# A change to a kernel

A Trainium2 kernel in Tile. Each change is traced through the code before it is run; then its result is given, and at the end why.

## The inputs

From the reference program:

~~~python
D_MODEL = 1024
BATCH = 1
SEQ = 1024
DEPTH = 2
GRID_W = 64
HEAD_DIM = 64
BLOCK = 128
A_HEADS = 8
A_KV = 2
B_HEADS = 8
B_KV = 2
WINDOW = 128
C_HEADS = 16
NA_ROWS = 8
NA_COLS = 16
MEM_LEN = 256
M_HEADS = 4
M_HEAD_DIM = 128
MEM_W = M_HEADS * M_HEAD_DIM
REL_BUCKETS = 32
REL_MAX_DIST = 128
ROPE_THETA = 10000.0
EPS = 1e-6
MIX_EVEN = A_HEADS * HEAD_DIM + B_HEADS * HEAD_DIM + MEM_W
MIX_ODD = C_HEADS * HEAD_DIM + MEM_W
SPLIT_EVEN = [A_HEADS * HEAD_DIM, A_KV * HEAD_DIM, A_KV * HEAD_DIM,
              B_HEADS * HEAD_DIM, B_KV * HEAD_DIM, B_KV * HEAD_DIM,
              MEM_W, MIX_EVEN]
SPLIT_ODD = [C_HEADS * HEAD_DIM, C_HEADS * HEAD_DIM, C_HEADS * HEAD_DIM,
             MEM_W, MIX_ODD]
IN_EVEN = sum(SPLIT_EVEN)
IN_ODD = sum(SPLIT_ODD)
N_EVEN = (DEPTH + 1) // 2
N_ODD = DEPTH // 2
kernel_name = "hybrid_grid_encoder_block"
_drawn_inputs = setup_inputs
def setup_inputs(seed: int = 0) -> dict:
    key = jax.random.key(seed)
    ks = jax.random.split(key, 16)
    f32 = jnp.float32
    nrm = lambda k, shp: jax.random.normal(k, shp, dtype=f32)
    return {
        "x": nrm(ks[0], (BATCH, SEQ, D_MODEL)),
        "mem": nrm(ks[1], (BATCH, MEM_LEN, D_MODEL)),
        "norm_gain": 1.0 + 0.05 * nrm(ks[2], (DEPTH, D_MODEL)),
        "mem_norm_gain": 1.0 + 0.05 * nrm(ks[3], (D_MODEL,)),
        "w_in_even": nrm(ks[4], (N_EVEN, D_MODEL, IN_EVEN)) * D_MODEL ** -0.5,
        "w_out_even": nrm(ks[5], (N_EVEN, MIX_EVEN, D_MODEL)) * MIX_EVEN ** -0.5,
        "q_norm_a": 1.0 + 0.05 * nrm(ks[6], (N_EVEN, HEAD_DIM)),
        "k_norm_a": 1.0 + 0.05 * nrm(ks[7], (N_EVEN, HEAD_DIM)),
        "sink_b": 0.5 * nrm(ks[8], (N_EVEN, B_HEADS)),
        "rel_bias": 0.5 * nrm(ks[9], (REL_BUCKETS, B_HEADS)),
        "w_in_odd": nrm(ks[10], (N_ODD, D_MODEL, IN_ODD)) * D_MODEL ** -0.5,
        "w_out_odd": nrm(ks[11], (N_ODD, MIX_ODD, D_MODEL)) * MIX_ODD ** -0.5,
        "rpb_c": 0.5 * nrm(ks[12], (N_ODD, C_HEADS, 2 * NA_ROWS - 1, 2 * NA_COLS - 1)),
        "w_mem_kv": nrm(ks[13], (DEPTH, D_MODEL, 2 * MEM_W)) * D_MODEL ** -0.5,
        "final_norm_gain": 1.0 + 0.05 * nrm(ks[14], (D_MODEL,)),
    }
def setup_inputs(seed=0):
    import zlib
    import numpy as np
    out = dict(_drawn_inputs(seed))
    spreads = {}
    factors = {'norm_gain': 5.645,
     'mem_norm_gain': 8.0,
     'q_norm_a': 8.0,
     'k_norm_a': 8.0,
     'sink_b': 8.0,
     'rel_bias': 3.356}
    for name, (base, spread) in spreads.items():
        noise = np.random.default_rng([zlib.crc32(name.encode()), seed]).standard_normal(out[name].shape)
        drawn = base * np.exp(spread * noise) if base else spread * noise
        out[name] = __import__('jax').numpy.asarray(drawn.astype(out[name].dtype))
    for name, factor in factors.items():
        out[name] = (out[name] * factor).astype(out[name].dtype)
    return out
~~~

## The kernel

This version passes the check below. Parts that the changes do not touch are left out, as marked.

~~~python
from collections import deque
from contextlib import ExitStack, contextmanager, nullcontext
import concourse.bass as bass
import concourse.tile as tile
import numpy as np
from concourse import mybir
F32 = mybir.dt.float32
F32R = mybir.dt.float32r
I32 = mybir.dt.int32
AF = mybir.ActivationFunctionType
OP = mybir.AluOpType
AX = mybir.AxisListType
PSUM = bass.MemoryType.PSUM
DRAM = bass.MemoryType.DRAM
T = 1024
D = 1024
KT = 8
MEM = 256
# ... lines 19 to 25 stand in the diff
    "prep": dict(w=40),
    "l0": dict(sink=300, score=20, exp=60, part=150, close=120),
    "out0": dict(w=300),
    "front": dict(w=100, norm=300, sink=20, evict=500),
    "l1": dict(first=300, sink=300, evict=300, exp=200, flip=-20, part=200, pv=-60, close=60),
    "out1": dict(sink=150),
}
ROWS = (8, 9, 10, 11, 0, 1, 2, 3, 4, 5, 6, 7)
OUT = (dict(y=(("q", "q", "k", "k", "va"), ("q", "q", "k", "k", "v"), ("H",) * 6, ("H",) * 6, ("q", "q", "k", "k", "va"),
               ("q", "q", "k", "k", "v"), ("q", "q", "k", "k", "va")),
            c=(("P", "P"), ("P", "P"), ("P", "P"), ("yb", "yb"))),
       dict(y=(("P", "P", "q", "q", "v"), ("k", "k", "k", "k", "q", "q"), ("H",) * 6, ("H",) * 6, ("P", "P", "q", "q", "v"),
               ("k", "k", "k", "k", "q", "q"), ("H",) * 6),
            c=(("H", "H"), ("H", "H"), ("mk", "sg"), ("yb", "yb"))))
# ... lines 40 to 45 left out
class Trunk:
    def __init__(self, tc, io):
        self.tc = tc
        self.nc = tc.nc
        self.io = io
# ... lines 51 to 55 left out
        self.later, self.waiting, self.copies = None, deque(), deque([], 8)
        self.pe, self.ready, self.due = self.nc.tensor, {}, 0
    def ahead(self, kind):
        n = self.offset.get(kind)
        return self.tc.high_priority(n) if n else nullcontext()
# ... lines 61 to 63 left out
    def st(self, tag, shape, dtype=F32, bufs=None, pool=None):
        tag = self.alias.get(tag, tag)
        pool = pool or self.pools.get(tag) or self.ph
        return pool.tile(list(shape), dtype, name=self.name(tag), tag=tag, bufs=bufs or self.bufs.get(tag, 1))
    def ps(self, tag, shape=(128, 512)):
        return self.pp.tile(list(shape), F32, name=self.name(tag), tag="p_" + tag, bufs=self.bufs["p_" + tag])
# ... lines 70 to 72 left out
    def phase(self, name, wsplit, side="left", **bufs):
        self.bufs = bufs
        self.wsplit = wsplit
        self.offset = AHEAD[name]
        with self.tc.tile_pool(name=name, bufs=1, reuse_waits="tile", side=side) as self.ph, \
                self.tc.tile_pool(name=name + "_ps", bufs=1, space=PSUM, reuse_waits="tile") as self.pp:
            yield
    def copy(self, out, in_, scale=1.0):
        return self.nc.scalar.activation(out, in_, AF.Copy, scale=scale)
# ... lines 82 to 84 left out
    def flip(self, outs_ins):
        for o, i in outs_ins:
            self.turned = self.fence = self.pe.transpose(o, i, self.ident)
# ... lines 88 to 108 left out
    def project(self, w, nts, moving, cols, sinks, units=tuple(range(KT // UNIT)), acc=None, now=None):
        nc = self.nc
        acc = acc or [[self.ps("pj") for _ in cols] for _ in nts]
        now = now or units
# ... lines 113 to 126 left out
    def tokens(self, w, nt, sink, natural=False):
# ... lines 128 to 133 left out
        cols = [(0, 512), (512, 512)]
        steps = self.token_steps(w, nt, moving, cols, sink)
# ... lines 136 to 140 left out
    def put_off(self):
        self.later = deque()
        yield
        self.waiting += self.later
        self.later = None
    def lazily(self, call, then=lambda r: None):
        def run():
            self.later = deque()
            r = call()
            steps, self.later = self.later, None
            for t in steps:
                yield from t
            then(r)
        self.waiting.append(run())
    def pull(self, n=None):
        while self.waiting and n != 0:
            with self.tc.issue_after(self.fence.ins) if n else nullcontext():
                if next(self.waiting[0], self) is self:
                    self.waiting.popleft()
                elif n:
                    n -= 1
    def units(self, w, nt):
        return [self.wunit(w[nt, :, u * UNIT * 128:(u + 1) * UNIT * 128]) for u in range(KT // UNIT)]
    def token_steps(self, w, nt, moving, cols, sink):
        ws = self.ready.pop(nt, None) or self.units(w, nt)
        for c, n in cols:
            a = self.ps("pj")
            for kt in range(KT):
                h, l = ws[kt // UNIT]
                mh, ml = moving(kt, c, n)
                with self.ahead("proj"):
                    for i, (s, m) in enumerate(((h, mh), (h, ml), (l, mh))):
                        self.pe.matmul(a[:, :n], s[:, kt % UNIT, :], m, start=(kt == 0 and i == 0),
                                         stop=(kt == KT - 1 and i == 2))
                if kt < KT - 1:
                    yield 3 * n
            with self.ahead("sink"):
                sink(a, c, n)
            yield 3 * n
# ... lines 180 to 186 left out
        for _ in range(3):
# ... lines 188 to 192 left out
        acc = None
# ... lines 194 to 201 left out
    def rstd_cols(self, parts, count, nb, rsqrt=None):
        nc = self.nc
        ss = self.ps("pv")
# ... lines 205 to 211 left out
    def rows_of(self, cols, nb, bank="tr"):
# ... lines 213 to 222 left out
        vt = self.st("vt", [128, 512])
# ... lines 224 to 235 left out
    def q_pair(self, w, nt, natural=False):
        nc = self.nc
        q0, q1 = (self.st("q", [128, T], F32R) for _ in range(2))
        def sink(p, c, n):
            a, b = (self.columns(t, c, n, natural) for t in (q0, q1))
            if natural:
                vt = self.st("vt", [128, 512])
                nc.vector.scalar_tensor_tensor(vt, p, 0.125, self.rows[:, c:c + n], op0=OP.mult, op1=OP.mult)
                vt = vt.rearrange("p (b r c) -> p b r c", r=16, c=8)
                self.copy(a[0:64], vt[0:64])
                self.copy(b[64:128], vt[64:128])
                nc.vector.tensor_tensor(a[64:128], vt[0:64], a[0:64], op=OP.subtract)
                nc.vector.tensor_tensor(b[0:64], vt[64:128], b[64:128], op=OP.subtract)
                return
            self.copy(a[0:64], p[0:64], 0.125)
            self.copy(b[64:128], p[64:128], 0.125)
            nc.vector.scalar_tensor_tensor(a[64:128], p[0:64], 0.125, a[0:64], op0=OP.mult, op1=OP.subtract)
            nc.vector.scalar_tensor_tensor(b[0:64], p[64:128], 0.125, b[64:128], op0=OP.mult, op1=OP.subtract)
        self.tokens(w, nt, sink)
# ... lines 255 to 262 stand in the diff
            for i in range(2):
                s = slice(64 * i, 64 * i + 64)
                h, l = (self.columns(t[i], c, n, natural) for t in (kh, kl))
                self.copy(h[s], p[s])
                nc.vector.tensor_tensor(l[s], p[s], h[s], op=OP.subtract)
            if c + n < T:
                return
            for i in range(2):
                s, o = slice(64 * i, 64 * i + 64), slice(64 - 64 * i, 128 - 64 * i)
# ... lines 272 to 278 stand in the diff
        return v
    def v_sink(self, natural):
        nc = self.nc
        v = self.st("v", [128, 8, 2, 128], F32R)
        def sink(p, c, n):
            vt = self.with_rstd(p, c, n, natural)
            if vt is p:
                vt = self.st("vt", [128, 512])
                self.copy(vt, p)
            q = self.ps("pj")
            self.flip((q[:, b * 128:(b + 1) * 128], vt[:, b * 128:(b + 1) * 128]) for b in range(4))
            o = v[:, c // 128:c // 128 + 4, :, :]
            qv = q.rearrange("p (b h d) -> p b h d", b=4, h=2)
            self.copy(o[:, :, :, 0:64], qv)
            nc.vector.tensor_tensor(o[:, :, :, 64:128], qv, o[:, :, :, 0:64], op=OP.subtract)
        return sink, v
    def values_of_two(self, w, vd, tag, bank, out, pieces=1, low=None):
# ... lines 296 to 308 left out
        for b in range(0, 8, 2):
# ... lines 310 to 327 left out
            yield 3072
    def gate(self, w, nt, tag="sg"):
        nc = self.nc
        sg = self.st(tag, [128, T])
        def sink(p, c, n):
            p = self.with_rstd(p, c, n)
            nc.scalar.activation(sg[:, c:c + n], p[:, :n], AF.Tanh, scale=0.5)
# ... lines 335 to 340 stand in the diff
        two = lambda t: t.rearrange("p (a n) -> p a n", a=2)
        with self.ahead("gate"):
            nc.vector.tensor_tensor(y, y, sg, op=OP.mult)
            if other is None:
                nc.gpsimd.tensor_tensor(sg[:, first], y[:, first], y[:, second], op=OP.subtract)
                h, l = sg.bitcast(F32R)[:, second], y.bitcast(F32R)[:, second]
                self.copy(h, y[:, second])
# ... lines 348 to 358 left out
    def gated_rows(self, sg, nt, y, yd):
        k = ROWS.index(nt)
        self.gated(sg, y, yd[k], yd[k - 6] if k >= 6 else None)
    def p_parts(self, tr, n):
        nc = self.nc
        ph = self.st("ph", [128, 512], F32R)
        pl = self.st("pl", [128, 512], F32R)
        with self.ahead("part"):
            self.copies.append(self.copy(ph[:, :n], tr[:, :n]))
            nc.vector.tensor_tensor(pl[:, :n], tr[:, :n], ph[:, :n], op=OP.subtract)
        return ph[:, :n], pl[:, :n]
# ... lines 370 to 399 left out
        ps = [self.ps("pj") for _ in range(2)]
        for kt in range(KT):
# ... lines 402 to 417 left out
    def mem_q(self, w, nt, tag="q"):
# ... lines 419 to 423 left out
        def sink(p, c, n):
            self.split(qh[:, c:c + n], ql[:, c:c + n], p[:, :n])
# ... lines 426 to 430 left out
        kh, kl = kv[:, 0, :], kv[:, 1, :]
# ... lines 432 to 454 left out
            o = self.ps("pv")
# ... lines 456 to 462 left out
    def mem_norm(self, pt, st, i=0, nb=4):
# ... lines 464 to 467 left out
    def mem_flips(self, pt, c):
        tr = self.ps("tr")
        with self.ahead("flip"):
            self.flip((tr[:, b * 128:(b + 1) * 128], pt[:, b, c * 128:(c + 1) * 128]) for b in range(4))
        return self.p_parts(tr, 512)
    def mem_pv(self, o, kv, c, parts):
        vh, vl = (kv[:, i, :].rearrange("p (c d) -> p c d", c=2)[:, c, :] for i in (2, 3))
        ph, pl = parts
# ... lines 476 to 482 stand in the diff
        nc.sync.dma_start(bias, self.io["band"][h0:h0 + 2].rearrange("h p k -> p h k"))
        for g in range(4):
            st = self.tiny(24)
            nm, sm, es, r, d = (st[:, 4 * j:4 * j + 4] for j in range(1, 6))
            pts = []
            o = self.ps("pv")
            ov = o.rearrange("p (h b q) -> p h b q", h=2, b=2)
            spans = []
            for b in range(2):
                blk = 2 * g + b
                lo, hi = max(0, blk - 1), min(8, blk + 2)
# ... lines 494 to 508 left out
            with self.ahead("exp"):
# ... lines 510 to 513 left out
                for b in range(2):
                    n = spans[b][2]
                    for i in range(2):
                        j = 2 * b + i
                        nc.scalar.activation(pts[b][:, i, :n], pts[b][:, i, :n], AF.Exp, bias=nm[:, j:j + 1],
                                             accum_out=sm[:, j:j + 1])
                nc.vector.tensor_tensor(r, sm, es, op=OP.add)
                nc.vector.reciprocal(r, r)
                for b in range(2):
# ... lines 523 to 531 stand in the diff
                tr = self.ps("tr")
                with self.ahead("flip"):
                    self.flip((tr[:, e * 256 + i * 128:e * 256 + (i + 1) * 128],
                               pts[b][:, i, (c - spans[b][0]) * 128:(c - spans[b][0] + 1) * 128])
                              for e, (b, c) in enumerate(two) for i in range(2))
                parts = self.p_parts(tr, 256 * len(two))
                self.pull(pulls)
# ... lines 539 to 554 left out
        nc, io = self.nc, self.io
# ... lines 556 to 582 left out
        part = self.st("xp", [128, 4, 2])[:, :n]
# ... lines 584 to 588 left out
        nc.vector.tensor_reduce(v, part, axis=AX.X, op=OP.add)
# ... lines 590 to 619 left out
        for kt in range(KT):
# ... lines 621 to 632 left out
        cg, sg = tables
# ... lines 634 to 659 left out
        p = self.ps("tr")[:, :n * 128]
# ... lines 661 to 698 left out
        nc, tc, io = self.nc, self.tc, self.io
        def quarter(q, parts, kps=range(4)):
# ... lines 701 to 729 left out
        units = []
# ... lines 731 to 767 left out
    def load(self, tag, src, shape=(128, T)):
        t = self.st(tag, shape, F32R)
        self.nc.sync.dma_start(t.bitcast(F32), src)
        return t
    def global_pair(self, qs, ks, v, kv, y, side):
        nc = self.nc
        kh, kl = ks
        pts = {}
        def scores(i, g, b):
            qb = qs[i][:, (2 * g + b) * 128:(2 * g + b + 1) * 128]
            s = self.ps("sa", (128, T))
            with self.ahead("score"):
                for c in range(0, T, 512):
                    nc.tensor.matmul(s[:, c:c + 512], qb, kh[:, c:c + 512], start=True, stop=False)
                    self.fence = nc.tensor.matmul(s[:, c:c + 512], qb, kl[:, c:c + 512], start=False, stop=True)
            st = self.tiny()
            pt = self.st("P", [128, T])
            with self.ahead("exp"):
                nc.vector.tensor_reduce(st[:, 0:1], s, axis=AX.X, op=OP.max, negate=True)
                nc.scalar.activation(pt, s, AF.Exp, bias=st[:, 0:1], accum_out=st[:, 1:2])
                nc.vector.reciprocal(st[:, 2:3], st[:, 1:2])
                self.normal = nc.gpsimd.tensor_scalar(pt, pt, st[:, 2:3], 0.5, op0=OP.mult, op1=OP.mult)
            pts[i, g, b] = pt
        todo = [(i, g, b) for i in range(2) for g in range(4) for b in range(2)]
        for _ in range(2):
            scores(*todo.pop(0))
            self.pull(4)
        for i in range(2):
            for g in range(4):
# ... lines 797 to 799 left out
                o = self.ps("pv")
                for c in range(0, 8, 2):
                    if c in (0, 4) and todo:
                        scores(*todo.pop(0))
                    tr = self.ps("tr")
# ... lines 805 to 809 left out
                    with self.ahead("pv"):
                        for k in range(2):
                            for part in parts:
                                nc.tensor.matmul(o[:, :256], v[:, c + k, kv, :], part[:, k * 256:(k + 1) * 256],
                                                 start=(c + k == 0 and part is parts[0]),
                                                 stop=(c + k == 7 and part is parts[1]))
                bt = self.st("bt", [64, 512])
                with self.ahead("close"):
                    self.copy(bt[:, :256], o[64:128, :256])
                    nc.vector.tensor_tensor(y[64 * i:64 * i + 64, g * 256:(g + 1) * 256], o[0:64, :256], bt[:, :256],
                                            op=OP.add)
    def near_bias(self, h):
# ... lines 822 to 892 stand in the diff
            if tag in ("v", "va"):
                t = self.st(tag, [128, 2, 2, 512], dtype)
                tiles += [t[:, 0], t[:, 1]]
            elif tag == "H":
                tiles.append(self.st(tag, [128, 2, 512], dtype, 16, self.hp))
# ... lines 898 to 900 left out
    def y_parts(self, yd, tags, kind):
        nc = self.nc
        parts = []
# ... lines 904 to 920 left out
        ready = deque()
        def load(i, u):
            t = self.st(tag, [128, 4, n])
            ts = [t[:, 0:2, :], t[:, 2:4, :]]
            for t, nt in zip(ts, (4 + i, i)):
                nc.sync.dma_start(t, w[nt].rearrange("p (j n) -> p j n", j=2)[:, :, u * n:u * n + n])
            ready.append((sd[i][:, :, u * n:u * n + n], ts))
# ... lines 928 to 951 left out
    def begin_out(self, w, first, banks, n=1):
        nc = self.nc
        for i in range(n):
            p = self.ps("pj")
            banks.append(p)
            for u in range(2):
                with self.ahead("w"):
                    raw = self.st("wraw", [128, UNIT * 128], pool=self.base, bufs=4)[:, :384]
                    nc.sync.dma_start(raw, w[i][:, u * 384:u * 384 + 384])
# ... lines 961 to 969 stand in the diff
        cut = [slice(u * 384, u * 384 + 384) for u in range(2)]
        def weights(i, kind):
            src = sd[i][:, "3124".index(kind[1]), :] if kind[0] == "s" else w[i if kind[1] == "1" else 4 + i][:, 768 * (kind[2] == "2"):]
# ... lines 973 to 977 left out
        def product(y, bank, ws, start, cols=slice(0, 512), ks=range(6)):
# ... lines 979 to 997 left out
        at = lambda c, i: c[i // 2][:, i % 2, :]
# ... lines 999 to 1035 left out
        fence = None
# ... lines 1037 to 1068 left out
        at = [xs[k // 2][:, k % 2, :] for k in range(KT)]
# ... lines 1070 to 1072 left out
        ss, rows = [self.ps("pv")[:, :2] for _ in range(2)], {}
# ... lines 1074 to 1108 left out
        cols = [slice(256 * h, 256 * h + 256) for h in range(2)]
# ... lines 1110 to 1120 left out
        first = root(0)
# ... lines 1122 to 1135 left out
    def front(self, w, pairs, order, values, plan, x1, squares, dests):
# ... lines 1137 to 1190 left out
        def end(nt, c, p, e=v):
            kind, dst = dests(nt)
            c = slice(512 * c, 512 * c + 512)
            if kind == "gate":
                t = self.st("vt", [128, 512])
                nc.scalar.activation(t, p, AF.Tanh, scale=0.5)
                e.scalar_tensor_tensor(p, t, 1.0, p, op0=OP.add, op1=OP.mult)
                nc.sync.dma_start(dst[:, c], p)
                return
            o = self.st("yb", [128, 2, 512], F32R)
            if kind == "mem":
# ... lines 1202 to 1213 stand in the diff
            with self.ahead("evict" if tag == "wq" else "sink"):
                c = self.st(tag, [128, 512])
                self.copy(c, z)
                e.tensor_tensor(c, c, x, op=OP.add)
# ... lines 1218 to 1236 left out
        first = [self.st("wq", [128, 512])] + raw(0)
        steps = operands()
        xs, parts = {}, deque()
        todo = deque((k, i) for k in "xz" for i in range(plan.count(k)))
        todo = deque((k, plan[:i].count(k)) for i, k in enumerate(plan) if k in "xz")
# ... lines 1242 to 1250 left out
        begun = 0
# ... lines 1252 to 1271 left out
                        z = self.ps(("pv", "tr")[j % 2])
# ... lines 1273 to 1322 left out
    def build(self):
        nc, tc, io = self.nc, self.tc, self.io
        with ExitStack() as ctx:
            E = ctx.enter_context
            self.dr = E(tc.tile_pool(name="dr", bufs=1, space=DRAM))
# ... lines 1328 to 1348 left out
            qd = self.dr.tile([4, 2, 128, T], F32, name="qa")
# ... lines 1350 to 1353 left out
            early = qk.enter_context(tc.tile_pool(name="qk", bufs=1, reuse_waits="tile"))
# ... lines 1355 to 1364 left out
            with self.phase("prep", ("act", "dve"), "right", p_pj=5, p_tr=3, rp=2, so=4, x=6, xt=3, rt1=2, rt2=1, rqn=1,
                            rss=3, ah=4, al=4, xv=3, xp=2, q=4, k=4):
                self.pools = {"q": early}
                with tc.tile_pool(name="start", bufs=1, reuse_waits="tile", side="right") as self.xp:
                    mq = self.project_a(qa, ka, va, qd, mem_h, kvd)
            mid = E(ExitStack())
            shared = mid.enter_context(tc.tile_pool(name="mid", bufs=1, reuse_waits="tile", side="right"))
            with self.phase("l0", ("pool", "pool"), q=4, k=4, mk=1, va=1, v=1, P=6, ph=3, pl=3, sg=2, yb=2, bt=1, vt=1, bias=1,
                            p_sa=2, p_tr=2, p_pv=1, p_pj=1):
# ... lines 1374 to 1380 stand in the diff
                def done(xs, sums, c0, n):
                    x1.extend(xs)
                    if c0 == 0:
                        new_h()
                    for kt in range(KT):
                        nc.sync.dma_start(x1d[kt][:, c0:c0 + n], xs[kt // 2][:, kt % 2, :])
# ... lines 1387 to 1398 left out
                tr = [self.ps("tr") for _ in range(2)]
                x = begun + [sa[0][:, 0, :], sa[1][:, 0, :], tr[1]]
                y = [tr[0], self.ps("pv"), sa[0][:, 1, :], sa[1][:, 1, :]]
                self.out_project(io["w_oe"], sd[0], yd[0], io["xT"], done, OUT[0], (x, y), first, 1)
            qk.close()
            gd, mqd, qd = dram(12, "g"), dram(4, "mq", (2, 128, T)), dram(8, "qc", (2, 128, T))
            with self.phase("front", ("act", "dve"), t1=8, t2=8, t3=8, t4=8, wq=8, vt=2, P=6, yb=2, p_x=5, p_y=1, p_pv=1, p_tr=1):
                self.pools = {"P": shared, "yb": shared}
                def dests(nt):
# ... lines 1408 to 1422 stand in the diff
                        x = xs[kt // 2][:, kt % 2, :]
                        nc.gpsimd.tensor_scalar(x, x, gains[kt], 1.0, op0=OP.mult, op1=OP.mult)
                    yield
                    y = self.rstd_cols(sums, len(sums), n // 128, self.inv_sqrt)
                    yield
# ... lines 1428 to 1430 left out
                    for p in (0, 1, 2, 3):
# ... lines 1432 to 1437 left out
                                nc.vector.scalar_tensor_tensor(o, o, gains[2 * p + i], rows, op0=OP.mult, op1=OP.mult)
                        nc.sync.dma_start(io["out"][2 * p:2 * p + 2, :, c0:c0 + n].rearrange("k p t -> p k t"), x)
                self.offset = AHEAD["out1"]
# ... lines 1441 to 1452 stand in the diff
            if j:
                qa = [self.load("q", qd[j][i]) for i in range(2)]
            with self.put_off():
                sg = [self.gate(w, E_G + k) for k in (j, 8 + j)]
                if j < 3:
                    next_mq = self.mem_q(w, E_QM + j + 1, tag=("v", "q")[j % 2])
                else:
                    qb = self.q_pair(w, E_QB, True)
            self.global_pair(qa, ka[kv], va, kv, y, side)
            self.gated_rows(sg[0], j, y, yd)
            if j == 3:
                kb = self.k_pair(w, E_KB, True)
# ... lines 1465 to 1471 left out
        for j in range(4):
            y = self.st("yb", [128, T])
            with self.put_off():
                if j < 3:
                    next_qb = self.q_pair(w, E_QB + j + 1, True)
                if j < 2:
                    sg = self.gate(w, E_G + 4 + j)
            if j == 3:
                first = self.y_parts(yd, OUT[0]["y"][0], "y11")
                begun = []
                self.lazily(lambda: self.gate(w, E_G + 6), lambda sg: self.gated_rows(sg, 6, y6, yd))
# ... lines 1483 to 1489 stand in the diff
            elif j == 2:
                y6, sgs = y, []
# ... lines 1492 to 1531 stand in the diff
            while self.due > 0:
                n = next(todo, None)
                if n is None:
                    return
                self.due -= n
        fill(16 * 1536)
        def scores(n):
            kh, kl = (kvm[n // 2][:, e, :] for e in range(2))
            q = qs.popleft()
            pt, st = self.st("P", [128, 4, MEM]), self.tiny()
            for i in range(0, 4, 2):
# ... lines 1543 to 1549 left out
                with self.ahead("exp"):
                    nc.vector.tensor_reduce(st[:, i:i + 2], s.rearrange("p (b k) -> p b k", b=2), axis=AX.X, op=OP.max,
                                            negate=True)
                    for b in range(2):
                        nc.scalar.activation(pt[:, i + b, :], s[:, b * MEM:(b + 1) * MEM], AF.Exp,
                                             bias=st[:, i + b:i + b + 1], accum_out=st[:, 8 + i + b:9 + i + b])
                    self.mem_norm(pt, st, i, 2)
                fill(SLOT)
# ... lines 1558 to 1563 stand in the diff
            h, g = divmod(n, 2)
            if g == 0:
                y = self.st("yb", [128, T])
                if h < 3:
                    with self.ahead("first"):
                        kvm[h + 1] = self.load("k", kvd[h + 1], (128, 4, MEM))
            now, pt = pt, scores(n + 1) if n < 7 else None
            o = self.ps("pv")
            for c in range(2):
                parts = self.mem_flips(now, c)
                fill(SLOT)
                self.mem_pv(o, kvm[h], c, parts)
            with self.ahead("close"):
# ... lines 1577 to 1623 stand in the diff
    t = np.arange(T).reshape(16, 8, 8)
    return t.transpose(1, 0, 2).reshape(-1)
def _constants():
# ... lines 1627 to 1659 left out
    d["w_oo"] = _tiles(rows(a["w_out_odd"][0]))
# ... lines 1661 to 1676 left out
    at = np.zeros((128, 5, 128), np.int64)
# ... lines 1678 to 1684 left out
    we = a["w_in_even"][0]
# ... lines 1686 to 1695 left out
    io = {k: nc.dram_tensor(k, v.shape, mybir.dt.from_np(v.dtype), kind="ExternalInput").ap() for k, v in arrays.items()}
# ... lines 1697 to 1704 left out
~~~

## The check

Each version is built for the chip and then run in the instruction-level simulator with its race detector on. The run must end, and the outputs must be finite and agree with the reference within bounds. A version can fail by a data race, a semaphore race, a deadlock, NaN or inf, wrong values, a read of memory that it has not written, or a refusal by the build. The simulator fills memory that was never written with NaN and refuses most reads of bytes that still belong to an earlier tile. Tile gives a tile its slot at its first write; tiles of one tag take their slots in the order in which the code first writes them, while other ready work may be reordered; a deadlock over slots is found when the kernel is built. The race detector takes semaphore waits and drains, with what follows from them, as order. Queue order serves between TensorE's matmuls and transposes, except in the row-tile case below; on another engine it does not order a compute instruction's write after an earlier compute instruction's read, whatever the distance. It also counts as data races, when nothing orders them, two engines on one PSUM bank and 32-partition quadrant, reads included; two matmuls from different row tiles of one tiling mode into one bank and quadrant; and two Pool instructions in which different Q7 cores both read or both write the same 16 partitions, the cores being counted from each operand's start partition. A wait on an engine's compute instruction covers its earlier compute instructions. Most reads of SBUF or PSUM bytes last written under another tensor's name are refused, padding included.

## Change 1, to the kernel above

~~~diff
--- before.py
+++ after.py
@@ -19,7 +19,9 @@
 EPS = 1e-6
 NEG = -1e30
 UNIT = 4
-SLOT = 5800
+SLOT = 5500
+STEP = 2020
+SIDE = (2, 2, 2, 2)
 E_QA, E_KA, E_VA, E_QB, E_KB, E_VB, E_QM, E_G = 0, 4, 5, 6, 10, 11, 12, 16
 O_Q, O_K, O_V, O_QM, O_G = 0, 8, 16, 24, 28
 AHEAD = {
@@ -255,8 +257,11 @@
         return q0, q1
     def k_pair(self, w, nt, natural=False):
         nc = self.nc
-        kh, kl = zip(*[[self.st("k", [128, T], F32R) for _ in range(2)] for _ in range(2)])
+        ks = []
         def sink(p, c, n):
+            if not ks:
+                ks.extend([self.st("k", [128, T], F32R) for _ in range(2)] for _ in range(2))
+            kh, kl = zip(*ks)
             p = self.with_rstd(p, c, n)[:, :n]
             if natural:
                 p = p.rearrange("p (b r c) -> p b r c", r=16, c=8)
@@ -272,7 +277,7 @@
                 nc.sync.dma_start(kh[i][o, :].bitcast(F32), kh[i][s, :].bitcast(F32))
                 nc.sync.dma_start(kl[i][o, :].bitcast(F32), kl[i][s, :].bitcast(F32))
         self.tokens(w, nt, sink)
-        return [(kh[i], kl[i]) for i in range(2)]
+        return ks
     def v_pair(self, w, nt, natural=False):
         sink, v = self.v_sink(natural)
         self.tokens(w, nt, sink, natural)
@@ -335,6 +340,14 @@
             nc.vector.scalar_tensor_tensor(sg[:, c:c + n], sg[:, c:c + n], 1.0, p[:, :n], op0=OP.add, op1=OP.mult)
         self.tokens(w, nt, sink)
         return sg
+    def gate_out(self, w, nt, dst, cols=((0, 512), (512, 512))):
+        nc = self.nc
+        def sink(p, c, n):
+            t = self.st("vt", [128, 512])
+            nc.scalar.activation(t, p, AF.Tanh, scale=0.5)
+            nc.vector.scalar_tensor_tensor(t, t, 1.0, p, op0=OP.add, op1=OP.mult)
+            nc.sync.dma_start(dst[:, c:c + n], t)
+        return self.token_steps(w, nt, lambda kt, c, n: tuple(t[kt][:, c:c + n] for t in self.h), list(cols), sink)
     def gated(self, sg, y, dst, other=None):
         nc = self.nc
         first, second = slice(0, 512), slice(512, T)
@@ -476,7 +489,7 @@
         with self.ahead("pv"):
             for e, (a, b) in enumerate(((vh, ph), (vl, ph), (vh, pl))):
                 self.pe.matmul(o, a, b, start=c + e == 0, stop=c * e == 2)
-    def window_pair(self, qs, ks, v, kv, h0, sink, y, pulls):
+    def window_pair(self, qs, ks, v, kv, h0, sink, y, pulls, side):
         nc = self.nc
         kh, kl = ks
         bias = self.st("bias", [128, 2, 384])
@@ -523,9 +536,12 @@
                     n = spans[b][2]
                     for i in range(2):
                         j = 2 * b + i
-                        nc.gpsimd.tensor_scalar(pts[b][:, i, :n], pts[b][:, i, :n], r[:, j:j + 1], 0.5,
-                                                op0=OP.mult, op1=OP.mult)
+                        normal = nc.gpsimd.tensor_scalar(pts[b][:, i, :n], pts[b][:, i, :n], r[:, j:j + 1], 0.5,
+                                                         op0=OP.mult, op1=OP.mult)
             todo = [(b, c) for b in range(2) for c in range(spans[b][0], spans[b][1])]
+            with self.tc.issue_after(normal.ins):
+                for _ in range(SIDE[g % 4]):
+                    next(side, None)
             self.pull(pulls)
             for t in range(0, len(todo), 2):
                 two = todo[t:t + 2]
@@ -822,71 +838,96 @@
         bm = self.st("bm", [128, 5, 128])
         self.nc.sync.dma_start(bm, self.io["offsets"][h])
         return bm
-    def near_head(self, q, ks, v, i, bm, y, side, pulls):
-        nc = self.nc
-        kh, kl = ks
-        p0 = 64 * i
-        pts = {}
-        acc = [self.ps("pv") for _ in range(2)]
-        def flips(j):
-            b0, b1 = max(0, j - 1), min(8, j + 2)
-            tr = self.ps("tr")
-            with self.ahead("flip"):
-                self.flip((tr[:, (b - b0) * 128:(b - b0 + 1) * 128], pts[b][:, (j - b + 1) * 128:(j - b + 2) * 128])
-                          for b in range(b0, b1))
-            return self.p_parts(tr, (b1 - b0) * 128)
-        def values(j, parts):
-            b0, b1 = max(0, j - 1), min(8, j + 2)
-            with self.ahead("pv"):
-                for part in parts:
-                    for a in range(2):
-                        lo, hi = max(b0, 4 * a), min(b1, 4 * a + 4)
-                        if lo < hi:
-                            nc.tensor.matmul(acc[a][:, (lo - 4 * a) * 128:(hi - 4 * a) * 128], v[:, j, i, :],
-                                             part[:, (lo - b0) * 128:(hi - b0) * 128],
-                                             start=(part is parts[0] and j == (0, 3)[a]),
-                                             stop=(part is parts[1] and j == (4, 7)[a]), skip_group_check=True)
-        def close(a):
-            bt = self.st("bt", [64, 512])
-            with self.ahead("close"):
-                self.copy(bt, acc[a][64:128, :])
-                nc.vector.tensor_tensor(y[p0:p0 + 64, a * 512:(a + 1) * 512], acc[a][0:64, :], bt, op=OP.add)
-        def scores(b):
-            lo, hi = max(0, b - 1), min(8, b + 2)
-            n = (hi - lo) * 128
+    def near(self, made, load_q, load_v, gate, yd, fill):
+        nc = self.nc
+        pts, parts, acc, pair = {}, {}, {}, {}
+        first = (made["q0"], made["k0"], made["v0"])
+        bms = deque(made["bm"])
+        def span(b):
+            return max(0, b - 1), min(8, b + 2)
+        def scores(n):
+            h, b = divmod(n, 8)
+            q, ks = pair[h // 2]["q"][h % 2], pair[h // 2]["k"][h % 2]
+            kh, kl = ks
+            lo, hi = span(b)
+            w = (hi - lo) * 128
             s = self.ps("s")
             qb = q[:, b * 128:(b + 1) * 128]
-            with self.ahead("score"):
-                nc.tensor.matmul(s[:, :n], qb, kh[:, lo * 128:hi * 128], start=True, stop=False)
-                self.fence = nc.tensor.matmul(s[:, :n], qb, kl[:, lo * 128:hi * 128], start=False, stop=True)
+            self.pe.matmul(s[:, :w], qb, kh[:, lo * 128:hi * 128], start=True, stop=False)
+            self.pe.matmul(s[:, :w], qb, kl[:, lo * 128:hi * 128], start=False, stop=True)
             pt = self.st("pn", [128, 384])
             st = self.tiny()
             k0 = (lo - b + 1) * 128
-            o = pt[:, k0:k0 + n]
+            o = pt[:, k0:k0 + w]
+            bm = bms[0]
             bias = bm[:, 2:5:2, :] if b == 0 else bm[:, 0:3:2, :] if b == 7 else bm[:, 1:4, :]
             with self.ahead("exp"):
                 nc.vector.tensor_tensor_reduce(o.rearrange("p (k e) -> p k e", e=128),
-                                               s[:, :n].rearrange("p (k e) -> p k e", e=128), bias,
-                                               op0=OP.add, op1=OP.max, scale=1.0, scalar=NEG, accum_out=st[:, 0:1])
-                nc.vector.tensor_scalar(st[:, 1:2], st[:, 0:1], -1.0, None, op0=OP.mult)
-                nc.scalar.activation(o, o, AF.Exp, bias=st[:, 1:2], accum_out=st[:, 2:3])
+                                               s[:, :w].rearrange("p (k e) -> p k e", e=128), bias,
+                                               op0=OP.add, op1=OP.min, scale=-1.0, scalar=-NEG, accum_out=st[:, 0:1])
+                nc.scalar.activation(o, o, AF.Exp, bias=st[:, 0:1], scale=-1.0, accum_out=st[:, 2:3])
                 nc.vector.reciprocal(st[:, 3:4], st[:, 2:3])
-                normal = nc.gpsimd.tensor_scalar(o, o, st[:, 3:4], 0.5, op0=OP.mult, op1=OP.mult)
-            pts[b] = pt
-            if b in (3, 7):
-                with self.tc.issue_after(normal.ins):
-                    next(side, None)
-        for b in range(10):
-            if b < 8:
-                scores(b)
-            if b > 1:
-                parts = flips(b - 2)
-            self.pull(pulls)
-            if b > 1:
-                values(b - 2, parts)
-            if b == 6:
-                close(0)
-        close(1)
+                nc.gpsimd.tensor_scalar(o, o, st[:, 3:4], 0.5, op0=OP.mult, op1=OP.mult)
+            pts[n] = pt
+        def flips(n):
+            h, j = divmod(n, 8)
+            b0, b1 = span(j)
+            tr = self.ps("tr")
+            self.flip((tr[:, (b - b0) * 128:(b - b0 + 1) * 128], pts[8 * h + b][:, (j - b + 1) * 128:(j - b + 2) * 128])
+                      for b in range(b0, b1))
+            return self.p_parts(tr, (b1 - b0) * 128)
+        def values(n):
+            h, j = divmod(n, 8)
+            b0, b1 = span(j)
+            if j == 0:
+                acc[h] = [self.ps("pv") for _ in range(2)]
+            v = pair[h // 2]["v"]
+            for part in parts[n]:
+                for a in range(2):
+                    lo, hi = max(b0, 4 * a), min(b1, 4 * a + 4)
+                    if lo < hi:
+                        self.pe.matmul(acc[h][a][:, (lo - 4 * a) * 128:(hi - 4 * a) * 128], v[:, j, h % 2, :],
+                                       part[:, (lo - b0) * 128:(hi - b0) * 128],
+                                       start=(part is parts[n][0] and j == (0, 3)[a]),
+                                       stop=(part is parts[n][1] and j == (4, 7)[a]), skip_group_check=True)
+            if j in (4, 7):
+                close(h, j // 5)
+        def close(h, a):
+            bt = self.st("bt", [64, 512])
+            p0, o, y = 64 * (h % 2), acc[h][a], pair[h // 2]["y"]
+            with self.ahead("close"):
+                self.copy(bt, o[64:128, :])
+                nc.vector.tensor_tensor(y[p0:p0 + 64, a * 512:(a + 1) * 512], o[0:64, :], bt, op=OP.add)
+        for n in range(128 + 4):
+            if 3 <= n < 131:
+                parts[n - 3] = flips(n - 3)
+            if n < 128:
+                j, at = divmod(n, 16)
+                if at == 0:
+                    if j == 0:
+                        q, k, v = first
+                    else:
+                        q, k, v = pair.pop("q"), made[f"k{j}"], None
+                    pair[j] = dict(q=q, k=k, v=v or pair.pop("v"))
+                scores(n)
+                if n % 8 == 7:
+                    bms.popleft()
+                    if n < 8 * 14:
+                        bms.append(self.near_bias(n // 8 + 2))
+                if j < 7 and at == 2:
+                    pair["q"] = load_q(j + 1)
+                if j < 7 and at == 5:
+                    pair["v"] = load_v(j + 1)
+                if at == 4:
+                    pair[j]["y"] = self.st("yb", [128, T])
+                if at == 12:
+                    pair[j]["g"] = gate(j)
+            if n >= 4:
+                values(n - 4)
+                if (n - 4) % 16 == 15:
+                    j = (n - 4) // 16
+                    self.gated_rows(pair[j]["g"], j, pair[j]["y"], yd)
+            fill(n)
     def halves(self, tags, dtype=F32):
         tiles = []
         for tag in tags:
@@ -961,9 +1002,9 @@
                     h, l = self.w_parts(raw, self.either())
                 for k in range(3):
                     for e, (s, m) in enumerate(((h, 0), (h, 1), (l, 0))):
-                        nc.tensor.matmul(p, s[:, k, :], first[3 * u + k][m], start=u + k + e == 0,
-                                         stop=u == 1 and k + e == 4, skip_group_check=True)
-                    yield
+                        self.pe.matmul(p, s[:, k, :], first[3 * u + k][m], start=u + k + e == 0,
+                                       stop=u == 1 and k + e == 4, skip_group_check=True)
+                    yield 1536
     def out_project(self, w, sd, yd, res, done, tags, banks, first, begun, last=False):
         nc = self.nc
         xb, yb = banks
@@ -1202,12 +1243,12 @@
                 h, l = (o[:, i, :] for i in range(2))
                 self.copy(h, p, 128.0 ** -0.5)
                 nc.vector.scalar_tensor_tensor(l, p, 128.0 ** -0.5, h, op0=OP.mult, op1=OP.subtract)
-            else:
-                for i in range(2):
-                    s, r = slice(64 * i, 64 * i + 64), slice(64 - 64 * i, 128 - 64 * i)
-                    self.copy(o[s, i, :], p[s], 0.125)
-                    nc.vector.scalar_tensor_tensor(o[r, i, :], p[s], 0.125, o[s, i, :], op0=OP.mult, op1=OP.subtract)
-            nc.sync.dma_start(dst[:, :, c].rearrange("i p n -> p i n"), o.bitcast(F32))
+                nc.sync.dma_start(dst[:, :, c].rearrange("i p n -> p i n"), o.bitcast(F32))
+                return
+            self.copy(o[:, 0, :], p, 0.125)
+            nc.vector.scalar_tensor_tensor(o[:, 1, :], p, 0.125, o[:, 0, :], op0=OP.mult, op1=OP.subtract)
+            for i in range(2):
+                nc.sync.dma_start(dst[i].rearrange("(e p) n -> p e n", e=2)[:, :, c], o[64 * i:64 * i + 64].bitcast(F32))
         def plus(a, b, op=OP.add):
             nc.vector.tensor_tensor(a, a, b, op=op)
         def finish(x, z, n1, tag, e=v):
@@ -1374,7 +1415,7 @@
                 self.pools = {"q": early, "k": early, "va": early, "P": shared, "yb": shared}
                 self.raw = True
                 self.pulls = 0, 2
-                first, begun = self.even(we, ka, qa, va, mq, qd, kvd[0], yd[0], sd[0])
+                first, begun = self.even(we, ka, qa, va, mq, qd, kvd[0], yd[0], sd[0], sd[1])
                 self.raw = False
                 rows1 = self.st("rows1", [128, 512], pool=self.base)
                 x1 = []
@@ -1408,15 +1449,15 @@
                     if nt >= O_G:
                         return "gate", gd[nt - O_G]
                     return ("mem", mqd[nt - O_QM]) if nt >= O_QM else ("q", qd[nt])
-                pairs = [(O_G + g, O_G + g + 1) for g in (8, 10, 0, 2, 4)] + [(O_QM, O_QM + 1), (O_QM + 2, O_QM + 3)]
+                pairs = [(O_G + g, O_G + g + 1) for g in (8, 10, 0, 2)] + [(n, n + 1) for n in (O_Q, O_QM, O_QM + 2, O_Q + 2, O_Q + 4, O_Q + 6)]
                 v2 = self.values_of_two(wo[O_V:O_V + 2], vd[0], "t4", ("y", "pv"), "vt", 4, nc.vector)
-                self.front(wo, pairs, (0, 1, 2, 5, 6, 3, 4), v2, "x.x.V2V2V2V1V2V2V2V1x2z2V2V2V2V1V2V2V2V1x2z2x2z2z2z2", x1, rows1, dests)
+                self.front(wo, pairs, (0, 1, 2, 5, 6, 3, 4, 7, 8, 9), v2, "x.x.V2V2V2V1V2V2V2V1x2z2V2V2V2V1V2V2V2V1x2z2x2z2z2z2", x1, rows1, dests)
             self.pools = {}
             mid.close()
             self.alias = {"P": "k"}
-            with self.phase("l1", ("pool", "pool"), q=4, k=8, mk=1, v=2, pn=6, ph=4, pl=4, sg=1, yb=2, bt=1, vt=2, bm=2,
+            with self.phase("l1", ("pool", "pool"), q=4, k=8, v=2, pn=6, ph=4, pl=4, sg=1, yb=2, bt=1, vt=2, bm=2,
                             p_s=2, p_tr=2, p_pv=2, p_pj=2):
-                first, begun = self.odd(wo, kvd[1], yd[1], vd, sd[1], mqd, qd, gd)
+                first, begun = self.odd(wo, kvd[1], yd[1], vd, mqd, qd, gd)
                 def done(xs, sums, c0, n):
                     gains = [self.gain[:, 24 + kt:25 + kt] for kt in range(KT)]
                     for kt in range(2):
@@ -1441,12 +1482,13 @@
                 x = begun + [self.ps("s") for _ in range(2)]
                 y = [self.ps(t) for t in ("tr", "tr", "pv", "pv")]
                 self.out_project(io["w_oo"], sd[1], yd[1], x1d, done, OUT[1], (x, y), first, 2, last=True)
-    def even(self, w, ka, qa, va, mq, qd, kvd, yd, sd):
+    def even(self, w, ka, qa, va, mq, qd, kvd, yd, sd, sd2):
         nc = self.nc
         kvm = self.load("mk", kvd[0], (128, 4, MEM))
         sink = self.st("sink", [128, 8])
         nc.scalar.dma_start(sink, self.io["sink_b"].to_broadcast([128, 8]))
         side = self.weight_sums(self.io["w_oe"], sd, "bias", nc.gpsimd)
+        side2 = self.weight_sums(self.io["w_oo"], sd2, "mk", nc.gpsimd)
         for j in range(4):
             kv = j // 2
             y = self.st("yb", [128, T])
@@ -1483,7 +1525,7 @@
                 self.lazily(lambda: self.gate(w, E_G + 7), sgs.append)
                 self.waiting.append(self.begin_out(self.io["w_oe"], first, begun))
                 self.pull(10)
-            self.window_pair(qb, kb[j // 2], vb, j // 2, 2 * j, sink, y, 1 if j == 2 else 2)
+            self.window_pair(qb, kb[j // 2], vb, j // 2, 2 * j, sink, y, 1 if j == 2 else 2, side2)
             self.pull()
             if j < 2:
                 self.gated_rows(sg, 4 + j, y, yd)
@@ -1492,40 +1534,66 @@
             qb = next_qb
         self.gated_rows(sgs[0], 7, y, yd)
         return first, begun
-    def opening(self, w, kvd, vd, mqd, gate, yd):
+    def odd(self, w, kvd, yd, vd, mqd, qd, gd):
         nc, tc = self.nc, self.tc
         self.pe = Pinned(tc, nc.tensor)
+        def gate(k):
+            sg = self.st("sg", [128, T])
+            nc.sync.dma_start(sg, gd[k])
+            return sg
+        def load_q(j):
+            return [self.load("q", qd[O_Q + j][i]) for i in range(2)]
+        def load_v(j):
+            return self.load("v", vd[j // 2][j % 2], (128, 8, 256)).rearrange("p b (h d) -> p b h d", h=2)
         with self.ahead("first"):
             kvm = {0: self.load("k", kvd[0], (128, 4, MEM))}
             load = lambda n: self.load("q", mqd[n // 2][:, :, n % 2 * 512:n % 2 * 512 + 512].rearrange("i p n -> p i n"), (128, 2, 512))
             qs = deque(load(n) for n in range(2))
-        made = {}
-        def lazily(name, call):
+        made, first, begun = {}, [], []
+        def keys(j):
             self.later = deque()
-            made[name] = call()
+            made[f"k{j}"] = self.k_pair(w, O_K + j)
             steps, self.later = self.later, None
-            for t in steps:
-                yield from t
+            return steps[0]
         of_two = lambda k, tag, pieces: self.values_of_two(w[O_V + k:O_V + k + 2], vd[k // 2], tag, ("pj",), "ph", pieces, nc.vector)
+        half = lambda k, c: (O_G + k, self.gate_out(w, O_G + k, gd[k], [(c, 512)]))
         def work():
             a, b, c = of_two(2, "v", 1), of_two(4, "k", 2), of_two(6, "v", 1)
-            q0 = lazily("q0", lambda: self.q_pair(w, O_Q))
-            first = next(q0)
+            g = self.gate_out(w, O_G + 6, gd[6])
+            now = next(g)
             next(a)
-            yield first
-            yield from q0
+            yield now
+            yield from g
             next(b)
             yield from a
             next(c)
             yield from b
+            self.ready[O_K] = self.units(w, O_K)
+            for _ in range(12):
+                yield next(c)
+            k = keys(0)
+            now = next(k)
+            self.ready[O_K + 1] = self.units(w, O_K + 1)
+            yield now
+            yield from k
             made["bm"] = [self.near_bias(i) for i in range(2)]
-            k0 = lazily("k0", lambda: self.k_pair(w, O_K))
-            self.ready[O_K] = self.units(w, O_K)
             yield from c
-            made["v"] = self.load("v", vd[0][0], (128, 8, 256)).rearrange("p b (h d) -> p b h d", h=2)
-            self.ready[O_Q + 1] = self.units(w, O_Q + 1)
-            yield from k0
-            yield from lazily("q1", lambda: self.q_pair(w, O_Q + 1))
+            made["v0"] = load_v(0)
+            todo = [(O_K + 1, keys(1)), (O_K + 2, keys(2)), half(4, 0), (O_K + 3, keys(3)), half(4, 512), (O_K + 4, keys(4)),
+                    (O_K + 5, keys(5)), half(5, 0), (O_K + 6, keys(6)), half(5, 512), (O_K + 7, keys(7)),
+                    (O_G + 7, self.gate_out(w, O_G + 7, gd[7]))]
+            for i, (_, steps) in enumerate(todo):
+                now = next(steps)
+                if i + 1 < len(todo):
+                    nt = todo[i + 1][0]
+                    self.ready[nt] = self.units(w, nt)
+                yield now
+                for k, now in enumerate(steps):
+                    if i == 0 and k == 3:
+                        made["open"] = True
+                    yield now
+            first.extend(self.y_parts(yd, OUT[1]["y"][0], "y11"))
+            yield from self.begin_out(self.io["w_oo"], first, begun, 2)
         todo = work()
         def fill(cols):
             self.due += cols
@@ -1558,6 +1626,8 @@
             if n + 2 < 8:
                 with self.ahead("first"):
                     qs.append(load(n + 2))
+            elif n == 7:
+                made["q0"] = load_q(0)
             return pt
         pt = scores(0)
         for n in range(8):
@@ -1577,47 +1647,12 @@
                 self.copy(y[:, g * 512:(g + 1) * 512], o)
             if g:
                 self.gated_rows(gate(8 + h), 8 + h, y, yd)
-        while not ("q1" in made):
+        while "open" not in made:
             fill(1)
         self.due = 0
-        self.waiting.append(todo)
+        self.near(made, load_q, load_v, gate, yd, lambda n: fill(STEP))
+        deque(todo, 0)
         self.pe = nc.tensor
-        return made
-    def odd(self, w, kvd, yd, vd, sd, mqd, qd, gd):
-        nc = self.nc
-        def qkv(j, q=None):
-            v = self.load("v", vd[j // 2][j % 2], (128, 8, 256)).rearrange("p b (h d) -> p b h d", h=2)
-            bm = [self.near_bias(2 * j + i) for i in range(2)]
-            return bm, self.k_pair(w, O_K + j), v, q or self.q_pair(w, O_Q + j)
-        def gate(k):
-            sg = self.st("sg", [128, T])
-            nc.sync.dma_start(sg, gd[k])
-            return sg
-        made = self.opening(w, kvd, vd, mqd, gate, yd)
-        now = [made[k] for k in ("bm", "k0", "v", "q0")]
-        side = self.weight_sums(self.io["w_oo"], sd, "mk", nc.gpsimd)
-        for j in range(8):
-            bm, ks, v, q = now
-            y = self.st("yb", [128, T])
-            if j < 7:
-                with self.put_off():
-                    now = qkv(j + 1, None if j else made["q1"])
-            else:
-                first = self.y_parts(yd, OUT[1]["y"][0], "y11")
-                begun, sgs = [], []
-                self.lazily(lambda: self.gate(w, O_G + 6), lambda sg: self.gated_rows(sg, 6, y6, yd))
-                self.lazily(lambda: self.gate(w, O_G + 7, "k"), sgs.append)
-                self.waiting.append(self.begin_out(self.io["w_oo"], first, begun, 2))
-            for i in range(2):
-                self.near_head(q[i], ks[i], v, i, bm[i], y, side, 2)
-            if j < 7:
-                self.pull()
-            if j < 6:
-                self.gated_rows(gate(j), j, y, yd)
-            if j == 6:
-                y6 = y
-        self.pull()
-        self.gated_rows(sgs[0], 7, y, yd)
         return first, begun
 _HALVES = np.arange(64).reshape(2, 2, 16).transpose(1, 0, 2).reshape(-1)
 def _perm():
~~~

### Trace

1. Hunks, in order.
 - `SLOT` 5800 to 5500; new `STEP = 2020` and `SIDE`.
 - `k_pair`: the four "k" tiles are made in the sink; the list `ks` is returned.
 - `gate_out`: "vt" tile, DMA to `gd[k]`.
 - `window_pair`: takes `side`, runs `next(side)` after `normal`.
 - `near` replaces `near_head`: tags "pn", "yb", "bt"; banks "s", "tr", "pv".
 - `begin_out` goes through `self.pe` and yields 1536.
 - `front`'s q eviction uses 128 partitions and two DMAs.
 - `front` gets ten pairs.
 - l1 loses `mk=1`.
 - `even` gets `side2` on tag "mk".
 - `odd` absorbs `opening`: `work`, `fill`, `near`.

2. `k_pair`. `ks.extend([st, st] for _ in range(2))` gives two [kh, kl] lists, and `zip(*ks)` gives kh and kl per head. `kh, kl = ks` in `scores` unpacks one of these. The list is empty until the first sink (step 8 of 16), so indexing it needs that sink traced earlier; this is counted in step 8.

3. The q eviction. Does the new row order break the dot product? Before, head 1 had its high part in rows 64-127 and its low part in rows 0-63. Now `"(e p) n -> p e n"` puts e=0 (high) in rows 0-63 for both heads. The key DMAs `kh[i][o, :]` from `kh[i][s, :]` put the same key in both halves, so the order does not matter. Shapes are [64, 2, 512] on both sides. The subtraction reads one PSUM input and one SBUF input, both from partition 0. The `mem` branch keeps its DMA and returns. Closed.

4. Who writes each query and gate? Pairs give gates 8-11 and 0-3, mem queries 24-27 and queries 0-7. Gates 4-7 now come only from `gate_out`: 6 and 7 whole, 4 and 5 in halves. The body of `front` that uses `order` and the plan is left out.

5. `side2`. It gets 4 window pairs x 4 groups x 2 = 32 calls; the removed code made 16 heads x 2 = 32 calls, so the same generator gets as many steps. `sd[1]` is now written in an earlier phase than its reader in `out_project`. The "mk" slot in l0 also held `kvm`, whose last use lies in left-out lines. In l1 `OUT[1]` still names "mk", which `self.bufs.get(tag, 1)` gives one slot.

6. `near` arithmetic. The reduction now makes o = -(s + bias) with a min, so st[:, 0] is minus the maximum; `Exp` with scale -1 gives exp(s + bias - max). Is `scalar=-NEG` the neutral element for min? It is 1e30, so yes, if scale applies to the sum as the rewrite takes it. For head 0, flips(0) come at n=3 and need blocks 0 and 1; flips(7) come at n=10 and need blocks 6 and 7. "pn" has 6 slots: at n, flips(n-3) read blocks n-4 to n-2, so blocks n-4 to n are five. They fit. Accumulators: values(7) of one head precede values(8), and `close` precedes the next `acc`. These starts and banks agree with the old j == (0, 3) and (4, 7).

7. How far is `work` when `near` begins? Fills in the opening are 24576 + 8x2x5500 + 8x2x5500 = 200576 columns. Work in front of keys(1): gate 6 is 16 steps of 1536 = 24576; keys(0) is 24576; each `values_of_two` covers 8 blocks x 8 kt x 3 x 256 = 49152 columns, 16 yields of 3072. Twelve `next(c)` leaving four fits that. The bare `next(a)`, `next(b)`, `next(c)` throw their value away, which suits a first yield that only loads weights; those lines are left out. The sum is 196608. The remaining 3968 columns take 3 steps of keys(1), then `fill(1)` runs to `k == 3`, that is 5 steps done. Step 8, where the "k" tiles are allocated, is not reached while mem tiles hold "k" slots. Then `self.due = 0`.

8. Deadlines in `near`, in steps of 1536 after the opening. keys(1) ends at 11, keys(2) 27, half(4,0) 35, keys(3) 51, half(4,512) 59, keys(4) 75, keys(5) 91, half(5,0) 99, keys(6) 115, half(5,512) 123, keys(7) 139, gate 7 155, `begin_out` 167. Before iteration n, n x 2020 columns have been asked for.
 - n=16: 32320, 22 steps; keys(1) needs 11. n=32: 43 against 27. n=48: 64 against 51. n=64: 85 against 75. n=80: 106 against 91. n=96: 127 against 115. n=112: 148 against 139. All keys are in time.
 - Gates load at `at == 12`. Gate 4, n=76: 153520 columns, 100 steps against 59. Gate 7, n=124: 250480, 164 against 155. Gate 5, n=92: 185840 columns, 121 steps (185856) against 123.

9. Gate 5 again. Within iteration 92, `pair[j]["g"] = gate(j)` stands above `fill(n)`, so only fills 0 to 91 count. `token_steps` issues `sink(a, c, n)` after the last kt, so the `dma_start(dst[:, c:c + n], t)` for columns 512-1023 is part of step 123. After `fill(92)`, 187860 columns, step 123 is issued: one iteration late. `nc.sync.dma_start(sg, gd[k])` reads all 1024 columns, so its second half is requested in code before any writer exists. Tile derives dependencies from the order of the trace, so the later store would wait for this load, not the reverse. No other line writes gd[5], since `front` no longer takes pair 4.

10. Could the count differ? Two more keys(1) steps at the opening would save it, and that would happen if the discarded first yields of `values_of_two` were real 3072-column steps. The `k == 3` mark and the order (`next(b)` before `yield from a`) speak for prefetch.

11. Remaining: `begin_out` ends at 167 steps within 132 x 2020 = 266640 columns (174 steps), and `deque(todo, 0)` drains anything left. `y_parts` for the output would ask for `yd` rows of heads and gates already traced; its body is left out.

12. Weighing: the late half of gate 5 is met on every schedule if the opening count holds, since it lies in code order. The load takes never-written DRAM, NaN-filled. The forecast is a read of memory not written, with the hidden yields of `values_of_two` as the main doubt.

Verdict before the run: it reads memory that it has not written, or goes out of bounds (chance of passing: 36 in 100).

### Result

The version produced NaN or inf.

~~~text
NonfiniteError: g5_9308 has 65536 nan elements, 50%
~~~

## Trying a fix

Step 9 found it: `g5` is gate 5, and 65536 elements, 50%, are columns 512-1023 of its 128 x 1024. The load at n=92 follows 121 steps; `half(5, 512)` stores in step 123. It must move ahead of `keys(6)`, keeping key deadlines and `STEP`.

~~~diff
--- before.py
+++ after.py
@@ -1581,5 +1581,5 @@
             made["v0"] = load_v(0)
             todo = [(O_K + 1, keys(1)), (O_K + 2, keys(2)), half(4, 0), (O_K + 3, keys(3)), half(4, 512), (O_K + 4, keys(4)),
-                    (O_K + 5, keys(5)), half(5, 0), (O_K + 6, keys(6)), half(5, 512), (O_K + 7, keys(7)),
+                    (O_K + 5, keys(5)), half(5, 0), half(5, 512), (O_K + 6, keys(6)), (O_K + 7, keys(7)),
                     (O_G + 7, self.gate_out(w, O_G + 7, gd[7]))]
             for i, (_, steps) in enumerate(todo):
~~~

Gate 5 now ends at step 107, against 121 traced before its load. `keys(6)` ends at 123, against 127 before n=96, and its tiles come at step 115, after `keys(4)` has had its last reader at n=79. Everything from `keys(7)` on keeps its place. The adjacent halves share a `ready` key, but each pops it before the next is filled. Left-out bodies and a race hidden behind the NaN remain the doubt; the order itself has margin. Chance of passing: 77 in 100.

The patched version passed the check.

The run confirms that gate 5's late second half was the fault; the patched version was not run on a chip. The patch cures it: the store is now traced before the load. `keys(6)` gives up eight steps of lead, 127 against 123 instead of 115. "It must move ahead of `keys(6)`" is too strong: loading gate 5 at n=93, after 123 steps, would also do on the count.

## Why change 1 failed

Tile orders accesses as they are traced, so a load gets no wait on a store that is traced after it, and it reads bytes that no line has written. Before the change `front` took the pair of gates 4 and 5 and stored both in an earlier phase, so `sg` could be loaded at any point of l1.

A chip (not run) would be harmed too: the load would take whatever HBM held into half of gate 5, giving wrong output.

The trace in hindsight. Step 9 decided it. Step 3 is false in one point that does not touch the verdict. The gate branch of `end` stores its `p` with `nc.sync.dma_start(dst[:, c], p)`, and the Trainium skill's page on PSUM says that DMA cannot reach PSUM. So the `p` handed to `end` lies in SBUF, and the subtraction has two SBUF inputs, not one from PSUM; both still start at partition 0.

Steps 7 and 8 hold on a recount: 200576 columns in the opening, 196608 of work, 3 steps and then 5 by `k == 3`; 100 steps for gate 4, 164 for gate 7. Step 11's 174 in all holds too.

Step 7's reading of the bare `next(a)`, `next(b)`, `next(c)` as prefetch, and step 10's doubt about it, rested on left-out lines of `values_of_two`; the result agrees with the count. Step 5's "mk" lines and step 11's `y_parts` also rested on left-out lines; the patched version keeps those lines and passes, so neither failed the check.

To carry over. When a producer moves into a generator metered by columns, count its steps up to each consumer's iteration, noting whether the consumer's line stands above or below that iteration's fill. Count the producer's last piece, as a load traced before its store gets no wait on it.
